# Modulated hybrid-attention layer with a top-4 mixture of 32 experts

A Trainium2 kernel in Tile, and a series of changes to it. Each change is traced through the code, then its result is given.

The kernel runs a modulated attention layer for 256 tokens, routes each token to four of 32 experts, and adds the expert outputs to the residual. `Slots` streams the weights by `nc.sync` DMAs through single-buffer tags `w0` to `w9`, and issues items in order, each once its slot has a pool and every earlier occupant of the slot is marked in `gone`. For each expert, TensorE gathers up to 64 tokens (96 from expert `N_LATE` on) with a one-hot matmul, multiplies by the gate and up weights, transposes, multiplies by the down weights and accumulates the result into the four PSUM tiles of `yps`, while ScalarE and VectorE evacuate PSUM and apply the activation. Tokens beyond 64 are handled in `tc.If` blocks guarded by `cnt`, whose row 0 holds the count of each expert and row 1 the maxima that open the outer blocks. The first `N_LATE` experts get this extra work after the loop from weights loaded again, and dependencies tracked per tile order all engines.

## The inputs

The reference program's inputs, by name, type and shape:

~~~text
x: float32 [1, 256, 1024]
c: float32 [1, 1024]
w_mod: float32 [1, 1024, 6144]
b_mod: float32 [1, 6144]
g_pre_mix: float32 [1, 1024]
g_post_mix: float32 [1, 1024]
w_in: float32 [1, 1024, 5120]
lambda_q1: float32 [1, 64]
lambda_k1: float32 [1, 64]
lambda_q2: float32 [1, 64]
lambda_k2: float32 [1, 64]
g_subln: float32 [1, 128]
w_branch_sb: float32 [1, 512, 1024]
w_branch_diff: float32 [1, 512, 1024]
w_out: float32 [1, 1024, 1024]
g_pre_ffn: float32 [1, 1024]
g_post_ffn: float32 [1, 1024]
w_router: float32 [1, 1024, 32]
b_router: float32 [1, 32]
w_gate_up: float32 [1, 32, 1024, 2048]
b_gate_up: float32 [1, 32, 2048]
w_down: float32 [1, 32, 1024, 1024]
b_down: float32 [1, 32, 1024]
~~~

## The kernel

This version passes the check below. Parts that the changes do not touch are left out, as marked.

~~~python
from contextlib import ExitStack
import concourse.bass as bass
import concourse.tile as tile
from concourse import mybir
from concourse._compat import with_exitstack
FT = mybir.dt.float32
FR = mybir.dt.float32r
I32 = mybir.dt.int32
U32 = mybir.dt.uint32
AF = mybir.ActivationFunctionType
OP = mybir.AluOpType
AX = mybir.AxisListType
PSUM = bass.MemoryType.PSUM
D = 1024
S = 256
NK = D // 128
E = 32
TOPK = 4
EPS = 1e-6
LAM_INIT = 0.2
N_SPLIT = 2
EXP_LN = "natural_log_exp_and_others"
N_LATE = 6
CHUNKS = ((64, 32), (96, 32), (128, 64), (192, 64))
class Slots:
    def __init__(self, nc):
        self.nc = nc
        self.items = []
        self.queue = {}
        self.gone = set()
        self.pools = {}
        self.tiles = {}
        self.issued = 0
    def occupant(self, name, slot):
        self.queue.setdefault(slot, []).append(name)
    def add(self, src, shape, slot, pieces=1):
        self.items.append((src, shape, slot, pieces))
        self.occupant(len(self.items) - 1, slot)
        return len(self.items) - 1
    def ready(self, name, slot):
        q = self.queue[slot]
        at = q.index(name)
        return slot in self.pools and all(o in self.gone for o in q[:at])
    def pump(self):
        while self.issued < len(self.items):
            src, shape, slot, pieces = self.items[self.issued]
            if not self.ready(self.issued, slot):
                return
            t = self.pools[slot].tile([128] + list(shape), FT, name=f"w{slot}", tag=f"w{slot}")
            n = shape[0] // pieces
            for i in range(pieces):
                self.nc.sync.dma_start(t[:, i * n:(i + 1) * n], src[:, i * n:(i + 1) * n])
            self.tiles[self.issued] = t
            self.issued += 1
    def again(self, i, slot):
        src, shape, _, _ = self.items[i]
        self.tiles[i] = self.pools[slot].tile([128] + list(shape), FT, name=f"w{slot}", tag=f"w{slot}")
        self.nc.sync.dma_start(self.tiles[i], src)
    def data(self, name, slot, shape, dt=FT):
        assert self.ready(name, slot), name
        return self.pools[slot].tile(shape, dt, name=name, tag=f"w{slot}")
    def done(self, *names):
        self.gone.update(names)
        self.pump()
    def get(self, i):
        return self.tiles[i]
@with_exitstack
def hybrid_layer(ctx: ExitStack, tc: tile.TileContext, x, c, w_mod, b_mod, g_pre_mix, g_post_mix,
# ... lines 69 to 73 left out
    W = Slots(nc)
    def rows_of(src, q, n):
        return src[q * n * 128:(q + 1) * n * 128].rearrange("(k p) f -> p k f", p=128)
    def mod_item(g, q, slot):
        c0, width = MODS[g]
        n = 4096 // width
        i_mod.setdefault(g, []).append(W.add(rows_of(w_mod[0, :, c0:c0 + width], q, n), (n, width), slot,
                                             2 if g == "a" and q == 3 else 1))
    MODS = {"a": (0, 2048), "g": (2048, 1024), "h": (3072, 1024), "s": (4096, 1024), "f": (5120, 1024)}
    i_mod, i_win = {}, []
# ... lines 84 to 88 left out
    for g in range(10):
        if g in between:
            mod_item(*between[g], 1 if g % 2 else 3)
        i_win.append(W.add(w_in[0, :, g * 512:(g + 1) * 512].rearrange("(k p) f -> p k f", p=128), (8, 512),
                           win_slot[g], 4 if g == 0 else 1))
    for name, slot in (("sb", 4), ("df", 5), ("gt", 6), ("yT", 7)):
        W.occupant(name, slot)
# ... lines 96 to 100 left out
    def moe_slot():
        return order[(len(W.items) - i_moe) % len(order)]
    i_gu, i_dn = {}, {}
    for j in range(E + 1):
        if j < E:
            i_gu[j] = [W.add(rows_of(w_gate_up[0, j], q, 2), (2, 2048), moe_slot()) for q in range(4)]
        if j > 0:
            i_dn[j - 1] = [W.add(rows_of(w_down[0, j - 1], q, 4), (4, D), moe_slot(), 4 if j == E and q else 1)
                           for q in range(2)]
    early = ctx.enter_context(tc.tile_pool(name="early", bufs=1))
    for slot in range(8):
        W.pools[slot] = early
    keep = ctx.enter_context(tc.tile_pool(name="keep", bufs=1))
    small = ctx.enter_context(tc.tile_pool(name="small", bufs=2))
    nc.scalar.preload_act_table_set(EXP_LN)
    rows = keep.tile([89, 128], FT, name="rows")
    r0 = 0
    cuts = {}
    for name, src in (("c", c), ("b_mod", b_mod), ("g_pre_mix", g_pre_mix), ("g_post_mix", g_post_mix),
                      ("g_pre_ffn", g_pre_ffn), ("g_post_ffn", g_post_ffn), ("g_subln", g_subln)):
        n = src.shape[1] // 128
        nc.scalar.dma_start(rows[r0:r0 + n, :], src.rearrange("o (r p) -> (o r) p", p=128))
        cuts[name] = r0
        r0 += n
    xt = keep.tile([128, 2, D], FT, name="xt")
    nc.sync.dma_start(xt, x[0].rearrange("(t p) d -> p t d", p=128))
    W.pump()
    ident = keep.tile([128, 128], FT, name="ident")
    nc.gpsimd.memset(ident, 0.0)
    nc.gpsimd.affine_select(out=ident, in_=ident, pattern=[[1, 128]], compare_op=OP.not_equal, fill=1.0,
                            base=0, channel_multiplier=-1)
    ones = keep.tile([128, 128], FT, name="ones")
    nc.vector.memset(ones, 1.0)
    eps = keep.tile([128, 1], FT, name="eps")
    nc.vector.memset(eps, EPS)
    iota = keep.tile([128, S], FT, name="iota")
    nc.gpsimd.iota(iota, pattern=[[1, S]], base=0, channel_multiplier=0, allow_small_or_imprecise_dtypes=True)
    cols = keep.tile([128, 89], FT, name="cols")
    modc = keep.tile([128, 48], FT, name="modc")
    af = keep.tile([128, NK], FT, name="af")
    bcol = keep.tile([128, E * 16], FT, name="bcol")
    br = keep.tile([128, E], FT, name="br")
    nc.gpsimd.dma_start(br, bass.AP(tensor=b_router.tensor, offset=b_router.offset, ap=[[0, 128], [1, E]]))
    ggf = keep.tile([128, NK], FT, name="ggf")
    comb = keep.tile([128, 2, E], FT, name="comb")
    rank = keep.tile([128, 2, E], FT, name="rank")
    cnt = keep.tile([1, 2, E + 1], I32, name="cnt")
    rs = keep.tile([128, 2], FT, name="rs")
    m8 = keep.tile([128, 2, 8], FT, name="m8")
    oh = keep.tile([128, 2, TOPK, E], FT, name="oh")
    msk = keep.tile([128, 2, E], FT, name="msk")
    def col(name, n=NK):
        return cols[:, cuts[name]:cuts[name] + n]
    state_act = {}
    def rstd_of(ssum, n, name, w=1):
        r = small.tile([128, w], FT, name=name + "_r")
        nc.scalar.activation(r, ssum, AF.Ln, bias=eps, scale=1.0 / n)
        state_act["exp"] = nc.scalar.activation(r, r, AF.Exp, scale=-0.5)
        return r
    class Mod:
        def __init__(self, g, psp, sbp, mtag, ptag, stag):
            self.g, self.psp, self.sbp, self.ptag, self.stag = g, psp, sbp, ptag, stag
            self.c0, self.width = MODS[g]
            self.w = self.width // 4
            self.ps = psp.tile([128, self.w], FT, name="ps_mod", tag=mtag)
        def step(self, q):
            n = 4096 // self.width
            wt = W.get(i_mod[self.g][q])
            for kk in range(n):
                k = q * n + kk
                for s in range(4):
                    mm(self.ps[32 * s:32 * s + 32, :], cact[:, k, :], wt[:, kk, self.w * s:self.w * (s + 1)],
                       start=(k == 0), stop=(k == NK - 1), skip_group_check=True)
            W.done(i_mod[self.g][q])
        def spread(self, k):
            wt = W.get(i_mod[self.g][k // 4])[:, k % 4, :]
            if k == 0:
                self.acc = self.sbp.tile([128, self.width], FT, name="mod_acc", tag="macc", bufs=1)
                nc.vector.tensor_scalar(self.acc, wt, sg[:, k:k + 1], None, op0=OP.mult)
            else:
                nc.vector.scalar_tensor_tensor(self.acc, wt, sg[:, k:k + 1], self.acc, op0=OP.mult, op1=OP.add)
            if k % 4 == 3:
                W.done(i_mod[self.g][k // 4])
        def gather_spread(self):
            for s in range(4):
                mm(self.ps[32 * s:32 * s + 32, :], ones[:, :32], self.acc[:, self.w * s:self.w * (s + 1)],
                   start=True, stop=True, skip_group_check=True)
            self.finish()
        def finish(self):
            rw = self.sbp.tile([128, self.w], FT, name="mod_rows", tag=self.stag)
            nc.vector.tensor_copy(rw, self.ps)
            nj = self.w // 128
            pt = self.psp.tile([128, nj, 128], FT, name="ps_modt", tag=self.ptag)
# ... lines 194 to 201 left out
    def mod(m):
        return modc[:, 8 * m:8 * m + 8]
    def bcast_row(dst, colt, psp, ptag):
        for h in range(2):
            pb = psp.tile([128, 4, 128], FT, name="ps_bc", tag=ptag)
            for j in range(4):
                k = 4 * h + j
                nc.tensor.transpose(pb[:, j, :], colt[:, k:k + 1].to_broadcast([128, 128]), ident)
            nc.vector.tensor_copy(dst[h], pb.rearrange("p a b -> p (a b)"))
    left = ExitStack()
    mq = left.enter_context(tc.tile_pool(name="mixl", bufs=1))
    def close_left():
        left.close()
        W.pools[8] = W.pools[9] = ctx.enter_context(tc.tile_pool(name="late", bufs=1))
        W.pump()
    with tc.tile_pool(name="mix", bufs=1, side="right") as mp, \
            tc.tile_pool(name="work", bufs=3, side="right") as wk, \
            tc.tile_pool(name="psp", bufs=3, space=PSUM) as psp, tc.tile_pool(name="psa", bufs=4, space=PSUM) as psa, \
            tc.tile_pool(name="psm", bufs=1, space=PSUM) as psm:
        def proj_ps(shape, name):
            return psp.tile(shape, FT, name=name, tag="p")
        def att_ps(shape, name):
            return psa.tile(shape, FT, name=name, tag="a")
        def wk3(shape, name, dt=FT):
            return wk.tile(shape, dt, name=name, tag="tc", bufs=3)
        cact = mp.tile([128, NK, 32], FT, name="cact")
        wra = mp.tile([128, NK, E], FT, name="wra")
        cst = mp.tile([128, E], FT, name="cst")
        sumi = mp.tile([128, E], FT, name="sumi")
        nc.vector.tensor_reduce(sumi, ident.rearrange("p (s e) -> p e s", e=E), AX.X, OP.add)
        wr = mp.tile([128, NK, E], FT, name="wr")
        nc.gpsimd.dma_start(wr, w_router[0].rearrange("(k p) e -> p k e", p=128))
        nuinc = mp.tile([128, 128], FT, name="nuinc")
# ... lines 235 to 237 left out
        nones = mp.tile([128, 128], FT, name="nones")
        nc.vector.memset(nones, -1.0)
        dist = mp.tile([128, 384], FT, name="dist")
# ... lines 241 to 247 left out
        lv = mp.tile([128, 4, 64], FT, name="lv")
        for i, src in enumerate((lambda_q1, lambda_k1, lambda_q2, lambda_k2)):
            nc.gpsimd.dma_start(lv[:, i, :], bass.AP(tensor=src.tensor, offset=src.offset, ap=[[0, 128], [1, 64]]))
        pc = psm.tile([128, 128], FT, name="ps_c", tag="m")
        nc.tensor.transpose(pc[:, :89], rows, ident[:89, :89])
        nc.vector.tensor_copy(cols, pc[:, :89])
        sg = mp.tile([128, NK], FT, name="sg")
# ... lines 255 to 260 left out
        for t in range(2):
            ss = small.tile([128, 1], FT, name="ss")
# ... lines 263 to 273 left out
        W.done("y1")
        ma = Mod("a", psm, wk, "m", "m", "tc")
        for q in range(4):
            ma.step(q)
        ma.finish()
        am = mp.tile([128, NK], FT, name="am")
        nc.vector.scalar_tensor_tensor(am, mod(1), 1.0, col("g_pre_mix"), op0=OP.add, op1=OP.mult)
        hT = mq.tile([128, 2, NK, S], FR, name="hT", tag="hT")
# ... lines 282 to 287 left out
        def split(w):
            hi = mq.tile(list(w.shape), FR, name="whi", tag="wh", bufs=N_SPLIT)
            lo = mq.tile(list(w.shape), FR, name="wlo", tag="wl", bufs=N_SPLIT)
            nc.scalar.copy(hi, w)
            nc.vector.tensor_tensor(lo, w, hi.bitcast(FT), op=OP.subtract)
            return hi, lo
        def passes(w_pair, x_pair):
            return ((w_pair[0], x_pair[0]), (w_pair[0], x_pair[1]), (w_pair[1], x_pair[0]))
# ... lines 296 to 300 left out
        def split_ahead(n):
            while state["next"] < len(quarters) and len(ready) < n:
# ... lines 303 to 309 left out
                elif kind == "br":
                    w = wt[:, :, 256 * q:256 * q + 256]
                else:
                    w = wt[:, q // 2 * 2:q // 2 * 2 + 2, 512 * (q % 2):512 * (q % 2) + 512]
                ready.append(split(w))
# ... lines 315 to 317 left out
        def next_quarter():
            split_ahead(N_SPLIT)
            return ready.pop(0)
# ... lines 321 to 348 left out
        def to(dst, scale=None):
            def evac(f0, ps):
                if f0:
                    nc.vector.tensor_scalar(dst[:, f0:f0 + 2, :], ps, scale or 1.0, None, op0=OP.mult)
                else:
                    nc.scalar.activation(dst[:, f0:f0 + 2, :], ps, AF.Copy, scale=scale or 1.0)
            return evac
        data = {}
        def unit(u):
# ... lines 358 to 369 left out
            if g < 6:
                d = data["sb" if g < 3 else "df"][g % 3]
                if g % 3 == 2:
                    unit_V(g, q, d)
                else:
                    unit_T(g, q, to(d, None if g % 3 else 0.125))
            else:
                unit_T(g, q, to(data["gt"][:, 4 * (g - 6):4 * (g - 5), :]))
        sbt = {}
        def diagonal(t):
            dg = t.rearrange("p (a b) -> p a b", b=128)[:, 0:3:2, :]
            nc.gpsimd.affine_select(out=dg, in_=dg, pattern=[[0, 2], [1, 128]], compare_op=OP.is_gt, fill=0.0,
                                    base=0, channel_multiplier=-1)
        def sb_z(hp):
# ... lines 384 to 391 left out
            for s in range(2):
                ab = wk.tile([128, 384], FT, name="ab", tag="ta", bufs=4)
# ... lines 394 to 396 left out
                rm = wk.tile([128, 384], FT, name="rm", tag="tb", bufs=2)
                nc.vector.scalar_tensor_tensor(rm, pzs[s], 0.0, ab, op0=OP.max, op1=OP.add)
                diagonal(rm)
                rms.append(rm)
            sbt[hp] = (pzs, rms)
        def sb_c(hp):
            pzs, rms = sbt[hp]
            aTs = []
            for pz, rm in zip(pzs, rms):
                mm(pz, nuinc, rm, start=False, stop=False, skip_group_check=True)
                mm(pz[:, 128:256], nones, rm[:, 256:384], start=False, stop=True, skip_group_check=True)
                aT = wk3([128, 384], "aT")
                nc.scalar.activation(aT, pz, AF.Exp)
                diagonal(aT)
                aTs.append(aT)
            sbt[hp] = aTs
# ... lines 413 to 426 left out
        lp = mp.tile([128, 2, 64], FT, name="lp")
        nc.vector.tensor_tensor(lp, lv[:, 0:4:2, :], lv[:, 1:4:2, :], op=OP.mult)
        ls = mp.tile([128, 2], FT, name="ls")
        nc.vector.tensor_reduce(ls, lp, AX.X, OP.add)
        nc.scalar.activation(ls, ls, AF.Exp)
        lam = mp.tile([128, 1], FT, name="lam")
        nc.vector.tensor_tensor(lam, ls[:, 0:1], ls[:, 1:2], op=OP.subtract)
        nc.vector.tensor_scalar(lam, lam, LAM_INIT, None, op0=OP.add)
        gsub = mp.tile([128, 1], FT, name="gsub")
# ... lines 436 to 438 left out
        def df_z(h):
            qd, kd, _ = data["df"]
            slope = 2.0 ** (-2.0 * (h + 1))
            mx = small.tile([128, 2, 2], FT, name="mx")
            sm = small.tile([128, 2, 2], FT, name="sm")
# ... lines 444 to 449 left out
            for s in range(2):
                z = wk.tile([128, 384], FT, name="z", tag="ta", bufs=4)
                nc.vector.scalar_tensor_tensor(z, dist, slope, pzs[s], op0=OP.mult, op1=OP.add)
                for qb in range(2):
                    nc.vector.tensor_reduce(mx[:, s, qb:qb + 1], z[:, cut[qb]], AX.X, OP.max, negate=True)
                for qb in range(2):
                    nc.scalar.activation(z[:, cut[qb]], z[:, cut[qb]], AF.Exp, bias=mx[:, s, qb:qb + 1],
# ... lines 457 to 465 left out
        def df_o(h):
# ... lines 467 to 471 left out
            wT = wk.tile([128, 384], FT, name="wT", tag="tb", bufs=2)
# ... lines 473 to 479 left out
            sd = small.tile([128, 2], FT, name="sd")
# ... lines 481 to 488 left out
        def df_t(h):
            od = dft[h]
            yd = data["yd"]
            pt = att_ps([128, S], "ps_ot")
            for qb in range(2):
                nc.tensor.transpose(pt[:, qb * 128:(qb + 1) * 128], od[:, qb, :], ident)
            nc.vector.tensor_scalar(yd[0][:, h, :], pt, gsub, None, op0=OP.mult)
            nc.vector.scalar_tensor_tensor(yd[1][:, h, :], pt, gsub, yd[0][:, h, :].bitcast(FT), op0=OP.mult,
                                           op1=OP.subtract)
        mods = {}
        def mod_step(g, k):
            if k == 0:
                mods[g] = Mod(g, psm, wk, "m", "m", "tc")
            mods[g].spread(k)
        def mod_part(g, q):
            if q == 0:
                mods[g] = Mod(g, psm, wk, "m", "m", "tc")
            mods[g].step(q)
            if q == 1:
                mods[g].finish()
        def mod_end(g):
            mods[g].gather_spread()
        def preload_exp_ln():
            nc.scalar.preload_act_table_set(EXP_LN)
# ... lines 513 to 528 left out
        gt, ys, yd = data["gt"], data["ys"], data["yd"]
        with tc.issue_after(state_act["exp"].ins):
            for h in range(4):
                last = nc.scalar.activation(gt[:, 4 * h:4 * h + 4, :], gt[:, 4 * h:4 * h + 4, :], AF.Sigmoid)
        with tc.issue_after(last.ins):
            preload_exp_ln()
        gtm = [wk.tile([128, 512], FT, name="gtm", tag="ta", bufs=4) for _ in range(2)]
        ggm = mp.tile([128, NK], FT, name="ggm")
# ... lines 537 to 551 left out
        mg = mq.tile([128, 2, NK, S], FR, name="mg", tag="hT")
# ... lines 553 to 571 left out
        pr = psm.tile([128, 2, E], FT, name="ps_r", tag="m")
        def out_unit(k2, h):
            if k2 == 0:
                for t in range(2):
                    pso[t, h] = att_ps([128, 512], "ps_out")
            wp = next_quarter()
            for t in range(2):
                for kk in range(2):
                    k = 2 * k2 + kk
                    for i, (w, a) in enumerate(passes(wp, (0, 1))):
                        mm(pso[t, h], mg[:, a, k, t * 128:(t + 1) * 128], w[:, kk, :],
                           start=(k == 0 and i == 0), stop=(k == NK - 1 and i == 2), skip_group_check=True)
        ss1 = small.tile([128, 2, 2], FT, name="ss1")
        ss2 = small.tile([128, 2, 2], FT, name="ss2")
        def out_half(t, h):
            if h == 0 and t:
                both = wk.tile([128, 2, 512], FT, name="tm2", tag="macc", bufs=1)
                tms[t, 0], tms[t, 1] = both[:, 0, :], both[:, 1, :]
            elif not t:
                tms[t, h] = wk.tile([128, 512], FT, name="tm", tag="ta", bufs=4)
            sq = wk3([128, 512], "sq")
            nc.scalar.activation(sq, pso[t, h], AF.Square, accum_out=ss1[:, h, t:t + 1])
            nc.vector.tensor_tensor(tms[t, h], pso[t, h], gtm[h], op=OP.mult)
        def total_rstd(ss, dst):
            st = small.tile([128, 2], FT, name="st")
            nc.vector.tensor_tensor(st, ss[:, 0, :], ss[:, 1, :], op=OP.add)
            nc.scalar.activation(dst, st, AF.Ln, bias=eps, scale=1.0 / D)
            nc.scalar.activation(dst, dst, AF.Exp, scale=-0.5)
        ro = small.tile([128, 2], FT, name="ro")
        def new_x(t, h):
            hs = slice(h * 512, (h + 1) * 512)
            nc.vector.scalar_tensor_tensor(xt[:, t, hs], tms[t, h], ro[:, t:t + 1], xt[:, t, hs], op0=OP.mult,
                                           op1=OP.add)
            sq = wk3([128, 512], "sqx")
            nc.scalar.activation(sq, xt[:, t, hs], AF.Square, accum_out=ss2[:, h, t:t + 1])
        def route_T(t, h):
            px = proj_ps([128, 4, 128], "ps_x1")
            for j in range(4):
                k = 4 * h + j
                nc.tensor.transpose(px[:, j, :], xt[:, t, k * 128:(k + 1) * 128], ident)
            xTs[t, h] = wk3([128, 4, 128], "xT")
            if h:
                nc.scalar.copy(xTs[t, h], px)
            else:
                nc.vector.tensor_copy(xTs[t, h], px)
        def route_mm(t, h):
            if h == 0:
                pqs[t] = proj_ps([128, 128], "ps_q")
            for s in range(4):
                mm(pqs[t][32 * s:32 * s + 32, :], wra[:, 4 * h + s, :], xTs[t, h][:, s, :], start=(h == 0),
                   stop=(h == 1), skip_group_check=True)
        def route_top(t):
# ... lines 624 to 627 left out
            lg = small.tile([128, E], FT, name="lg")
            nc.vector.scalar_tensor_tensor(lg, pl, rs[:, t:t + 1], cst, op0=OP.mult, op1=OP.add)
            ix = small.tile([128, 8], U32, name="ix")
            nc.vector.max(m8[:, t, :], lg)
            nc.vector.max_index(ix, m8[:, t, :], lg)
            ixf = small.tile([128, TOPK], FT, name="ixf")
            nc.vector.tensor_copy(ixf, ix[:, :TOPK])
            nc.vector.tensor_tensor(oh[:, t], iota[:, None, :E].to_broadcast([128, TOPK, E]),
                                    ixf[:, :, None].to_broadcast([128, TOPK, E]), op=OP.is_equal)
            nc.vector.tensor_reduce(msk[:, t, :], oh[:, t].rearrange("p j e -> p e j"), AX.X, OP.add)
        def route_rank(t):
            for i in range(t + 1):
                mm(pr[:, t, :], ones, msk[:, i, :], start=(i == 0), stop=False)
            mm(pr[:, t, :], nuinc, msk[:, t, :], start=False, stop=True)
            nc.vector.scalar_tensor_tensor(rank[:, t, :], pr[:, t, :], 1.0, msk[:, t, :], op0=OP.add, op1=OP.mult)
            nc.vector.tensor_scalar(rank[:, t, :], rank[:, t, :], -1.0, None, op0=OP.add)
        for k2 in range(4):
            for h in range(2):
                out_unit(k2, h)
                if k2 == 3:
                    for t in range(2):
                        out_half(t, h)
        close_left()
        total_rstd(ss1, ro)
        for t in range(2):
            for h in range(2):
                new_x(t, h)
                route_T(t, h)
                route_mm(t, h)
        total_rstd(ss2, rs)
        for t in range(2):
            route_top(t)
            route_rank(t)
    bf = mod(3)
    mk = ctx.enter_context(tc.tile_pool(name="moe", bufs=1, side="right"))
    wk = ctx.enter_context(tc.tile_pool(name="ework", bufs=1, side="right"))
    dram = ctx.enter_context(tc.tile_pool(name="dram", bufs=1, space=bass.MemoryType.DRAM))
    aov = mk.tile([128, 256], FT, name="aov")
    aov_far = dram.tile([128, 1280], FT, name="aov_far")
    rp = mk
    bd = wk.tile([2 * E, 512], FT, name="bd", tag="guo")
    for h in range(2):
        nc.gpsimd.dma_start(bd[h * E:(h + 1) * E, :], b_down[0, :, h * 512:(h + 1) * 512])
    psy = ctx.enter_context(tc.tile_pool(name="psy", bufs=1, space=PSUM))
    pst = ctx.enter_context(tc.tile_pool(name="pst", bufs=2, space=PSUM))
    yps = [[psy.tile([128, 512], FT, name=f"y{t}{h}") for h in range(2)] for t in range(2)]
    def counts_and_weights():
        pn = pst.tile([1, E], FT, name="ps_n", tag="t")
        for t in range(2):
            mm(pn, ones[:, 0:1], msk[:, t, :], start=(t == 0), stop=(t == 1))
        cf = rp.tile([1, E + 2], FT, name="cf")
        nc.vector.memset(cf, 0.0)
        nc.vector.tensor_copy(cf[:, 1:E + 1], pn)
        nc.vector.tensor_copy(cnt[:, 0, :], cf[:, 1:E + 2])
        nc.vector.tensor_reduce(cf[:, E + 1:E + 2], cf[:, 1:1 + N_LATE], AX.X, OP.max)
        nc.vector.memset(cf[:, 1:1 + N_LATE], 0.0)
        nc.vector.tensor_tensor(cnt[:, 1, :], cf[:, 0:E + 1], cf[:, 1:E + 2], op=OP.max)
        pw = rp.tile([128, 2, TOPK], FT, name="pw")
        ng = rp.tile([128, 2], FT, name="ng")
        nc.vector.tensor_scalar(ng, m8[:, :, 0], -1.0, None, op0=OP.mult)
        sm4 = rp.tile([128, 2], FT, name="sm4")
        for t in range(2):
            nc.scalar.activation(pw[:, t, :], m8[:, t, :TOPK], AF.Exp, bias=ng[:, t:t + 1], accum_out=sm4[:, t:t + 1])
        nc.vector.reciprocal(sm4, sm4)
        nc.vector.tensor_tensor(pw, pw, sm4[:, :, None].to_broadcast([128, 2, TOPK]), op=OP.mult)
        for t in range(2):
            nc.vector.tensor_tensor(oh[:, t], oh[:, t], pw[:, t, :, None].to_broadcast([128, TOPK, E]), op=OP.mult)
            nc.vector.tensor_reduce(comb[:, t, :], oh[:, t].rearrange("p j e -> p e j"), AX.X, OP.add)
    psg = ctx.enter_context(tc.tile_pool(name="psg", bufs=1, space=PSUM))
    def modulated(dst, src, k):
        if k % 2:
            nc.scalar.activation(dst, src, AF.Identity, bias=bf[:, k:k + 1], scale=af[:, k:k + 1])
        else:
            nc.vector.tensor_scalar(dst, src, af[:, k:k + 1], bf[:, k:k + 1], op0=OP.mult, op1=OP.add)
    def gather(experts, s0, C, tag):
        n = len(experts)
        p = wk.tile([128, 2, n, C], FT, name="p", tag="p")
        for t in range(2):
            for i, e in enumerate(experts):
                nc.vector.tensor_scalar(p[:, t, i, :], iota[:, s0:s0 + C], rank[:, t, e:e + 1], rs[:, t:t + 1],
                                        op0=OP.is_equal, op1=OP.mult)
        xe = wk.tile([128, NK, n, C], FT, name="xe", tag=tag)
        w = 2 if n * C > 128 else 4
        for k0 in range(0, NK, w):
            px = pst.tile([128, w, n * C], FT, name="ps_x", tag="t")
            for j in range(w):
                for t in range(2):
                    mm(px[:, j, :], xt[:, t, (k0 + j) * 128:(k0 + j + 1) * 128],
                       p[:, t].rearrange("p a b -> p (a b)"), start=(t == 0), stop=(t == 1))
            for j in range(w):
                k = k0 + j
                modulated(xe[:, k].rearrange("p a b -> p (a b)"), px[:, j, :], k)
        return xe
    def scatter_rows(e, s0, tag, bufs, C=64):
        n = 128 // C
        pw = wk.tile([128, 2, n, C], FT, name="pwt", tag="pwt")
        for t in range(2):
            nc.vector.tensor_scalar(pw[:, t], iota[:, None, s0:s0 + C].to_broadcast([128, n, C]),
                                    rank[:, t, e:e + 1], comb[:, t, e:e + 1], op0=OP.is_equal, op1=OP.mult)
        pp = pst.tile([128, S], FT, name="ps_s", tag="t")
        for t in range(2):
            nc.tensor.transpose(pp[:, t * 128:(t + 1) * 128], pw[:, t].rearrange("p a b -> p (a b)"), ident)
        st = wk.tile([128, S], FT, name="st_e", tag=tag, bufs=bufs)
        nc.scalar.copy(st, pp)
        return st
    def up_mm(e, C, xe, release=False):
        n = 128 // C
        nb = 4 // n
        pg = psg.tile([128, nb, 512], FT, name="ps_g", tag="g")
        for k in range(NK):
            wt = W.get(i_gu[e][k // 2])
            for b in range(nb):
                for s in range(n):
                    c0 = s * nb * 512 + b * 512
                    mm(pg[s * C:(s + 1) * C, b, :], xe[:, k, :], wt[:, k % 2, c0:c0 + 512],
                       start=(k == 0), stop=(k == NK - 1), skip_group_check=True)
            if release and k % 2:
                W.done(i_gu[e][k // 2])
        return pg
    def up_out(pg, b, tag, bufs):
        gu = wk.tile([128, 512], FT, name="gu", tag=tag, bufs=bufs)
        if b % 2:
            nc.vector.tensor_copy(gu, pg[:, b, :])
        else:
            nc.scalar.copy(gu, pg[:, b, :])
        return gu
    def up_act(e, C, b, gu, act):
        pt = pst.tile([128, 4, 128], FT, name="ps_t", tag="t")
        for j in range(4):
            nc.tensor.transpose(pt[:, j, :], gu[:, j * 128:(j + 1) * 128], ident)
        gate = wk.tile([128, 4, 64], FT, name="gate", tag="gate")
        up = wk.tile([128, 4, 64], FT, name="up", tag="up")
        sig = act[:, 4 * b:4 * b + 4, :]
        for m, dst in enumerate((gate, up)):
            b0 = e * 16 + 8 * m
            if C == 64:
                nc.vector.tensor_tensor(dst, pt[:, :, 64 * m:64 * m + 64],
                                        bcol[:, b0 + 4 * b:b0 + 4 * b + 4, None].to_broadcast([128, 4, 64]),
                                        op=OP.add)
            else:
                bias = bcol[:, b0:b0 + 8].rearrange("p (s j) -> p j s", j=4)
                nc.vector.tensor_tensor(dst.rearrange("p j (s c) -> p j s c", c=C),
                                        pt[:, :, 64 * m:64 * m + 64].rearrange("p j (s c) -> p j s c", c=C),
                                        bias[:, :, :, None].to_broadcast([128, 4, 2, C]), op=OP.add)
        nc.vector.tensor_scalar(gate, gate, 7.0, None, op0=OP.min)
        nc.scalar.activation(sig, gate, AF.Sigmoid, scale=1.702)
        nc.vector.tensor_scalar(up, up, 7.0, -7.0, op0=OP.min, op1=OP.max)
        nc.vector.scalar_tensor_tensor(up, up, 1.0, gate, op0=OP.add, op1=OP.mult)
        nc.vector.tensor_tensor(sig, sig, up, op=OP.mult)
    def down_32(e, act, tag):
        pd = pst.tile([128, 512], FT, name="ps_d", tag="t")
        for k in range(NK):
            wt = W.get(i_dn[e][k // 4])
            a = act[:, k % 4, (k // 4) * 32:(k // 4) * 32 + 32]
            for h in range(2):
                c0 = 64 * h + 32 * (k % 2)
                mm(pd[c0:c0 + 32, :], a, wt[:, k % 4, h * 512:(h + 1) * 512], start=(k < 2), stop=(k >= NK - 2),
                   skip_group_check=True)
        dn = wk.tile([128, 512], FT, name="dn", tag=tag)
        nc.vector.tensor_copy(dn, pd)
        return dn
    def down(e, C, act, tag, release=False):
        nj = C // 8
        pd = pst.tile([128, 512], FT, name="ps_d", tag="t")
        for k in range(NK):
            wt = W.get(i_dn[e][k // 4])
            a = act[:, k % nj, (k // nj) * C:(k // nj) * C + C]
            for h in range(2):
                mm(pd[64 * h:64 * h + C, :], a, wt[:, k % 4, h * 512:(h + 1) * 512],
                   start=(k == 0), stop=(k == NK - 1), skip_group_check=True)
            if release and k % 4 == 3:
                W.done(i_dn[e][k // 4])
        dn = wk.tile([128, 512], FT, name="dn", tag=tag)
        if e < E - 1:
            nc.vector.tensor_copy(dn, pd)
        else:
            state_act["down"] = nc.scalar.copy(dn, pd)
        return dn
    def more_scatter(e, i, a):
        s0, C = CHUNKS[i]
        st = scatter_rows(e, s0, "so", 1, C)
        scatter(down(e, C, a, "guo") if C == 64 else down_32(e, a, "guo"), st)
    def scatter(dn, st, first=False):
        for t in range(2):
            for h in range(2):
                mm(yps[t][h], st[64 * h:64 * h + 64, t * 128:(t + 1) * 128], dn[64 * h:64 * h + 64, :],
                   start=first, stop=False, skip_group_check=True)
    def scatter_bias():
        c2 = wk.tile([128, 2, 2, E], FT, name="c2", tag="pwt")
        nc.vector.tensor_copy(c2, comb[:, :, None, :].to_broadcast([128, 2, 2, E]))
        pct = pst.tile([2 * E, S], FT, name="ps_ct", tag="t")
        for t in range(2):
            nc.tensor.transpose(pct[:, t * 128:(t + 1) * 128], c2[:, t].rearrange("p a e -> p (a e)"), ident)
        ct = wk.tile([2 * E, S], FT, name="ct", tag="so")
        nc.vector.tensor_copy(ct, pct)
        for t in range(2):
            for h in range(2):
                mm(yps[t][h], ct[h * E:(h + 1) * E, t * 128:(t + 1) * 128], bd[h * E:(h + 1) * E, :], start=False,
                   stop=False, skip_group_check=True)
    def chunk_act(i, write):
        s0, C = CHUNKS[i]
        if i == 0:
            return aov.rearrange("p (j m) -> p j m", m=64), None
        a = wk.tile([128, C // 8, 64], FT, name="ao", tag="xo")
        far = aov_far[:, (s0 - 96) * 8:(s0 - 96 + C) * 8].rearrange("p (j m) -> p j m", m=64)
        if not write:
            nc.scalar.dma_start(a, far)
        return a, far
    def more_down(e, i, count):
        s0, C = CHUNKS[i]
        with tc.If(count > s0):
            more_scatter(e, i, chunk_act(i, False)[0])
            if i + 1 < len(CHUNKS):
                more_down(e, i + 1, count)
    def more_up(e, i, count):
        s0, C = CHUNKS[i]
        with tc.If(count > s0):
            xo = gather([e], s0, C, "xo")[:, :, 0, :] if i else pairs[e // 2][:, :, e % 2, 64:96]
            pg = up_mm(e, C, xo)
            a, far = chunk_act(i, True)
            for b in range(C // 32):
                up_act(e, C, b, up_out(pg, b, "guo", 1), a)
            if far is not None:
                nc.scalar.dma_start(far, a)
            if i + 1 < len(CHUNKS):
                more_up(e, i + 1, count)
    def all_more(e, i, count):
        s0, C = CHUNKS[i]
        with tc.If(count > s0):
            if i == 0:
                for q in range(4):
                    W.again(i_gu[e][q], redo_slots[q])
                for q in range(2):
                    W.again(i_dn[e][q], redo_slots[4 + q])
            pg = up_mm(e, C, gather([e], s0, C, "xo")[:, :, 0, :])
            a = wk.tile([128, C // 8, 64], FT, name="ao", tag="xo")
            for b in range(C // 32):
                up_act(e, C, b, up_out(pg, b, "guo", 1), a)
            more_scatter(e, i, a)
            if i + 1 < len(CHUNKS):
                all_more(e, i + 1, count)
    def load_count(i, j):
        return nc.values_load(cnt[0:1, i, j:j + 1], min_val=0, max_val=S)
    last = [W.items[k][2] for k in i_dn[E - 1]]
    redo_slots = [i for i in order if i not in last]
    pairs, acts, sts, dns = {}, {}, {}, {}
    def gather_pair(j):
        pairs[j // 2] = gather([j, j + 1], 0, 64 if j < N_LATE else 96, "xe")
    for j in range(E):
        if j % 2 == 0:
            gather_pair(j)
        pg = up_mm(j, 64, pairs[j // 2][:, :, j % 2, 0:64], j < N_LATE)
        gus = [up_out(pg, b, "gu", 2) for b in range(2)]
        if j == 0:
            counts_and_weights()
        if j >= 2:
            scatter(dns[j - 2], sts[j - 2], j == 2)
        if j == 3:
            scatter_bias()
        if j:
            dns[j - 1] = down(j - 1, 64, acts[j - 1], "dn", j <= N_LATE)
        acts[j] = wk.tile([128, 8, 64], FT, name="act", tag="act", bufs=2)
        for b in range(2):
            up_act(j, 64, b, gus[b], acts[j])
        sts[j] = scatter_rows(j, 0, "st_e", 2)
        if j >= N_LATE:
            with tc.If(load_count(1, j) > 64):
                if j > N_LATE:
                    more_down(j - 1, 0, load_count(0, j - 1))
                more_up(j, 0, load_count(0, j))
        W.done(*(i_gu[j] if j >= N_LATE else []), *(i_dn[j - 1] if j > N_LATE else []))
    scatter(dns[E - 2], sts[E - 2])
    gtf = wk.tile([128, 2, 512], FT, name="gtf", tag="xe")
    gtf = [gtf[:, h, :] for h in range(2)]
    bcast_row(gtf, ggf, pst, "t")
    with tc.If(load_count(1, E) > 64):
        more_down(E - 1, 0, load_count(0, E - 1))
        for e in range(N_LATE):
            all_more(e, 0, load_count(0, e))
    dns[E - 1] = down(E - 1, 64, acts[E - 1], "dn")
    with tc.issue_after(state_act["down"].ins):
        nc.scalar.preload_act_table_set(EXP_LN)
    scatter(dns[E - 1], sts[E - 1])
    for t in range(2):
        ss = small.tile([128, 2], FT, name="sso")
        tmp, sq = (W.pools[i].tile([128, 2, 512], FT, name="fin", tag=f"w{i}") for i in redo_slots[2 * t:2 * t + 2])
        for h in range(2):
            nc.scalar.activation(sq[:, h, :], yps[t][h], AF.Square, accum_out=ss[:, h:h + 1])
            nc.vector.tensor_tensor(tmp[:, h, :], yps[t][h], gtf[h], op=OP.mult)
        sa = small.tile([128, 1], FT, name="sa")
        nc.vector.tensor_tensor(sa, ss[:, 0:1], ss[:, 1:2], op=OP.add)
        r = rstd_of(sa, D, "rz")
        for h in range(2):
            hs = slice(h * 512, (h + 1) * 512)
            nc.vector.scalar_tensor_tensor(tmp[:, h, :], tmp[:, h, :], r, xt[:, t, hs], op0=OP.mult, op1=OP.add)
            eng = nc.sync if h else nc.scalar
            eng.dma_start(out[0, t * 128:(t + 1) * 128, hs], tmp[:, h, :])
_INS = ['x', 'c', 'w_mod', 'b_mod', 'g_pre_mix', 'g_post_mix', 'w_in', 'lambda_q1', 'lambda_k1', 'lambda_q2',
        'lambda_k2', 'g_subln', 'w_branch_sb', 'w_branch_diff', 'w_out', 'g_pre_ffn', 'g_post_ffn', 'w_router',
        'b_router', 'w_gate_up', 'b_gate_up', 'w_down', 'b_down']
_OUTS = [((1, S, D), 'float32')]
def kernel(**inputs):
    import numpy as _np
    import concourse.bacc as _bacc
    import concourse.tile as _tile
    from concourse import mybir as _mybir
    from concourse.bass_utils import run_bass_kernel_spmd as _run
    nc = _bacc.Bacc("TRN2", target_bir_lowering=False, num_devices=1)
    arrays, args = {}, []
    for name in _INS:
        a = _np.ascontiguousarray(inputs[name])
        arrays[f"in_{name}_dram"] = a
        args.append(nc.dram_tensor(f"in_{name}_dram", a.shape, _mybir.dt.from_np(a.dtype), kind="ExternalInput").ap())
    for i, (shape, dtype) in enumerate(_OUTS):
        dt = _mybir.dt.from_np(_np.dtype(dtype))
        args.append(nc.dram_tensor(f"out_{i}_dram", shape, dt, kind="ExternalOutput").ap())
    with _tile.TileContext(nc) as tc:
        hybrid_layer(tc, *args)
    r = _run(nc, [arrays], core_ids=[0])
    got = tuple(r.results[0][f"out_{i}_dram"] for i in range(len(_OUTS)))
    return got[0]
~~~

## The check

Each version is built for the chip and then run in the instruction-level simulator with its race detector on. The run must end, and the outputs must be finite and agree with the reference within bounds. A version can fail by a data race (a PSUM bank conflict among them), a semaphore race, a deadlock, NaN or inf, wrong values, a read of memory that it has not written, or a refusal by the build. The simulator fills memory that was never written with NaN and refuses most reads of bytes that still belong to an earlier tile. Tile gives a tile its slot at its first write; tiles of one tag take their slots in the order in which the code first writes them, while other ready work may be reordered; a deadlock over slots is found when the kernel is built.

## Change 1, to the kernel above

~~~diff
--- before.py
+++ after.py
@@ -681,7 +681,8 @@
         nc.vector.tensor_copy(cnt[:, 0, :], cf[:, 1:E + 2])
         nc.vector.tensor_reduce(cf[:, E + 1:E + 2], cf[:, 1:1 + N_LATE], AX.X, OP.max)
         nc.vector.memset(cf[:, 1:1 + N_LATE], 0.0)
-        nc.vector.tensor_tensor(cnt[:, 1, :], cf[:, 0:E + 1], cf[:, 1:E + 2], op=OP.max)
+        nc.vector.tensor_tensor(cnt[:, 1, :E], cf[:, 0:E], cf[:, 1:E + 1], op=OP.max)
+        nc.vector.tensor_reduce(cnt[:, 1, E - 1:E], cf[:, E - 1:E + 2], AX.X, OP.max)
         pw = rp.tile([128, 2, TOPK], FT, name="pw")
         ng = rp.tile([128, 2], FT, name="ng")
         nc.vector.tensor_scalar(ng, m8[:, :, 0], -1.0, None, op0=OP.mult)
@@ -870,40 +871,45 @@
         return nc.values_load(cnt[0:1, i, j:j + 1], min_val=0, max_val=S)
     last = [W.items[k][2] for k in i_dn[E - 1]]
     redo_slots = [i for i in order if i not in last]
-    pairs, acts, sts, dns = {}, {}, {}, {}
+    pairs, gus, acts, sts, dns = {}, {}, {}, {}, {}
     def gather_pair(j):
         pairs[j // 2] = gather([j, j + 1], 0, 64 if j < N_LATE else 96, "xe")
+    def activate(j):
+        acts[j] = wk.tile([128, 8, 64], FT, name="act", tag="act")
+        for b in range(2):
+            up_act(j, 64, b, gus[j][b], acts[j])
     for j in range(E):
-        if j % 2 == 0:
-            gather_pair(j)
-        pg = up_mm(j, 64, pairs[j // 2][:, :, j % 2, 0:64], j < N_LATE)
-        gus = [up_out(pg, b, "gu", 2) for b in range(2)]
-        if j == 0:
-            counts_and_weights()
         if j >= 2:
             scatter(dns[j - 2], sts[j - 2], j == 2)
         if j == 3:
             scatter_bias()
+        if j % 2 == 0:
+            gather_pair(j)
         if j:
+            activate(j - 1)
+        pg = up_mm(j, 64, pairs[j // 2][:, :, j % 2, 0:64], j < N_LATE)
+        gus[j] = [up_out(pg, b, "gu", 2) for b in range(2)]
+        if j == 0:
+            counts_and_weights()
+        else:
+            sts[j - 1] = scatter_rows(j - 1, 0, "st_e", 2)
             dns[j - 1] = down(j - 1, 64, acts[j - 1], "dn", j <= N_LATE)
-        acts[j] = wk.tile([128, 8, 64], FT, name="act", tag="act", bufs=2)
-        for b in range(2):
-            up_act(j, 64, b, gus[b], acts[j])
-        sts[j] = scatter_rows(j, 0, "st_e", 2)
         if j >= N_LATE:
             with tc.If(load_count(1, j) > 64):
                 if j > N_LATE:
                     more_down(j - 1, 0, load_count(0, j - 1))
                 more_up(j, 0, load_count(0, j))
+                if j == E - 1:
+                    more_down(j, 0, load_count(0, j))
+                    for e in range(N_LATE):
+                        all_more(e, 0, load_count(0, e))
         W.done(*(i_gu[j] if j >= N_LATE else []), *(i_dn[j - 1] if j > N_LATE else []))
+    activate(E - 1)
     scatter(dns[E - 2], sts[E - 2])
     gtf = wk.tile([128, 2, 512], FT, name="gtf", tag="xe")
     gtf = [gtf[:, h, :] for h in range(2)]
     bcast_row(gtf, ggf, pst, "t")
-    with tc.If(load_count(1, E) > 64):
-        more_down(E - 1, 0, load_count(0, E - 1))
-        for e in range(N_LATE):
-            all_more(e, 0, load_count(0, e))
+    sts[E - 1] = scatter_rows(E - 1, 0, "st_e", 2)
     dns[E - 1] = down(E - 1, 64, acts[E - 1], "dn")
     with tc.issue_after(state_act["down"].ins):
         nc.scalar.preload_act_table_set(EXP_LN)
~~~

The change delays each expert's activation and row scatter by one iteration, and moves the last expert's `more_down` and the `all_more` calls into the loop's final `tc.If`, guarded by a three-way maximum. Two things are to be checked: whether the earlier tiles in `redo_slots` can be released before `W.again` writes there inside that `tc.If`, and whether `cnt[:, 1, E - 1]` covers every count guarded there.

`all_more` makes six `W.again` calls, into `redo_slots[0]` to `redo_slots[5]`, each a tag with `bufs=1`. The last eight weight items are `i_gu[31]` (four), `i_dn[30]` (two) and `i_dn[31]` (two). `last` removes the slots of `i_dn[31]`, so the other six items sit in `redo_slots`. Ten slots have pools, so with each slot once in `order` that list has at most eight entries, and at least four of the six writes need a slot held by `i_gu[31]` or `i_dn[30]`.

In the same outer `tc.If`, `more_down(j - 1, ...)` reads `i_dn[30]` and `more_up(j, ...)` reads `i_gu[31]`. A conditional block is one scheduling unit, so those tiles, made outside it, are released only after it. The nested `tc.If` of `all_more` waits for the slot, the release waits for the outer block, and the outer block waits for its nested block. `W.done` frees no slot: it marks names and pumps further items.

`cf[:, k + 1]` receives the count of expert `k`, so `cf[:, E - 1:E + 2]` covers experts 30 and 31 and the maximum of the first six. The guard holds; the slots deadlock.

Verdict: it deadlocks.

Result: the version deadlocked.

~~~text
DeadlockException: Deadlock detected!
Tile w6_19592 (needed by I-19587, BassTileConditionalBlock from kernel.py::857) is waiting for a slot of tag 'w6' (without tag= or offset=, a tile's tag is its name) of pool 'early' (bufs=1); all of that tag's slots are held by w6_18168.
If the tiles on a line above must be live at the same time, raise bufs= for their tag or give some of them another tag.
  line 950, in kernel: with _tile.TileContext(nc) as tc:
~~~

## Change 2, to the kernel above

~~~diff
--- before.py
+++ after.py
@@ -681,7 +681,9 @@
         nc.vector.tensor_copy(cnt[:, 0, :], cf[:, 1:E + 2])
         nc.vector.tensor_reduce(cf[:, E + 1:E + 2], cf[:, 1:1 + N_LATE], AX.X, OP.max)
         nc.vector.memset(cf[:, 1:1 + N_LATE], 0.0)
-        nc.vector.tensor_tensor(cnt[:, 1, :], cf[:, 0:E + 1], cf[:, 1:E + 2], op=OP.max)
+        nc.vector.tensor_tensor(cf[:, 0:E], cf[:, 0:E], cf[:, 1:E + 1], op=OP.max)
+        nc.vector.tensor_copy(cnt[:, 1, :E], cf[:, 0:E])
+        nc.vector.tensor_tensor(cnt[:, 1, E - 1:E], cf[:, E - 1:E], cf[:, E + 1:E + 2], op=OP.max)
         pw = rp.tile([128, 2, TOPK], FT, name="pw")
         ng = rp.tile([128, 2], FT, name="ng")
         nc.vector.tensor_scalar(ng, m8[:, :, 0], -1.0, None, op0=OP.mult)
@@ -870,40 +872,45 @@
         return nc.values_load(cnt[0:1, i, j:j + 1], min_val=0, max_val=S)
     last = [W.items[k][2] for k in i_dn[E - 1]]
     redo_slots = [i for i in order if i not in last]
-    pairs, acts, sts, dns = {}, {}, {}, {}
+    pairs, gus, acts, sts, dns = {}, {}, {}, {}, {}
     def gather_pair(j):
         pairs[j // 2] = gather([j, j + 1], 0, 64 if j < N_LATE else 96, "xe")
+    def activate(j):
+        acts[j] = wk.tile([128, 8, 64], FT, name="act", tag="act")
+        for b in range(2):
+            up_act(j, 64, b, gus[j][b], acts[j])
     for j in range(E):
-        if j % 2 == 0:
-            gather_pair(j)
-        pg = up_mm(j, 64, pairs[j // 2][:, :, j % 2, 0:64], j < N_LATE)
-        gus = [up_out(pg, b, "gu", 2) for b in range(2)]
-        if j == 0:
-            counts_and_weights()
         if j >= 2:
             scatter(dns[j - 2], sts[j - 2], j == 2)
         if j == 3:
             scatter_bias()
+        if j % 2 == 0:
+            gather_pair(j)
         if j:
+            activate(j - 1)
+        pg = up_mm(j, 64, pairs[j // 2][:, :, j % 2, 0:64], j < N_LATE)
+        gus[j] = [up_out(pg, b, "gu", 2) for b in range(2)]
+        if j == 0:
+            counts_and_weights()
+        else:
+            sts[j - 1] = scatter_rows(j - 1, 0, "st_e", 2)
             dns[j - 1] = down(j - 1, 64, acts[j - 1], "dn", j <= N_LATE)
-        acts[j] = wk.tile([128, 8, 64], FT, name="act", tag="act", bufs=2)
-        for b in range(2):
-            up_act(j, 64, b, gus[b], acts[j])
-        sts[j] = scatter_rows(j, 0, "st_e", 2)
         if j >= N_LATE:
             with tc.If(load_count(1, j) > 64):
                 if j > N_LATE:
                     more_down(j - 1, 0, load_count(0, j - 1))
                 more_up(j, 0, load_count(0, j))
+                if j == E - 1:
+                    more_down(j, 0, load_count(0, j))
+                    for e in range(N_LATE):
+                        all_more(e, 0, load_count(0, e))
         W.done(*(i_gu[j] if j >= N_LATE else []), *(i_dn[j - 1] if j > N_LATE else []))
+    activate(E - 1)
     scatter(dns[E - 2], sts[E - 2])
     gtf = wk.tile([128, 2, 512], FT, name="gtf", tag="xe")
     gtf = [gtf[:, h, :] for h in range(2)]
     bcast_row(gtf, ggf, pst, "t")
-    with tc.If(load_count(1, E) > 64):
-        more_down(E - 1, 0, load_count(0, E - 1))
-        for e in range(N_LATE):
-            all_more(e, 0, load_count(0, e))
+    sts[E - 1] = scatter_rows(E - 1, 0, "st_e", 2)
     dns[E - 1] = down(E - 1, 64, acts[E - 1], "dn")
     with tc.issue_after(state_act["down"].ins):
         nc.scalar.preload_act_table_set(EXP_LN)
~~~

The change delays each expert's activation by one iteration, folds the post-loop `tc.If` into the one at `j == E - 1`, and computes its guard through an in-place maximum on `cf`. Two things are to be checked: whether the overlapping `tensor_tensor` on `cf` reads each element before overwriting it, and whether the tiles holding `redo_slots` can be released before `W.again` writes there inside that `tc.If`.

`cf[:, 0:E]` is both output and first input, and the second input is `cf[:, 1:E + 1]`. The Trainium skill's page "VectorE: DVE Perf Modes" gives an fp32 `tensor_tensor` only the mode of one element per cycle, streamed in ascending order. Step `i` reads `cf[i]` and `cf[i + 1]` and writes `cf[i]`, which no later step reads. Entry `E + 1`, the maximum of the first six counts, is outside the write, so the guard at `E - 1` is right.

`all_more` calls `W.again` on six entries of `redo_slots`, each tag with `bufs=1`. The items `i_gu[31]` and `i_dn[30]` hold six slots outside `last`. With ten pooled slots, each once in `order`, `redo_slots` has at most eight entries, so at least four calls need a slot held by those items.

`more_up(j, ...)` and `more_down(j - 1, ...)` read these items inside the same outer `tc.If`, which is scheduled as one unit. Their release comes after that block, the nested block of `all_more` needs the release, and the outer block cannot end without the nested one. This circle is a deadlock.

Verdict: it deadlocks.

Result: the version deadlocked.

~~~text
DeadlockException: Deadlock detected!
Tile w6_19593 (needed by I-19588, BassTileConditionalBlock from kernel.py::858) is waiting for a slot of tag 'w6' (without tag= or offset=, a tile's tag is its name) of pool 'early' (bufs=1); all of that tag's slots are held by w6_18169.
If the tiles on a line above must be live at the same time, raise bufs= for their tag or give some of them another tag.
  line 951, in kernel: with _tile.TileContext(nc) as tc:
~~~

## Change 3, to the kernel above

This one passes the check and is taken as given; a later change starts from it.

~~~diff
--- before.py
+++ after.py
@@ -142,6 +142,7 @@
     br = keep.tile([128, E], FT, name="br")
     nc.gpsimd.dma_start(br, bass.AP(tensor=b_router.tensor, offset=b_router.offset, ap=[[0, 128], [1, E]]))
     ggf = keep.tile([128, NK], FT, name="ggf")
+    bd = keep.tile([2 * E, 512], FT, name="bd")
     comb = keep.tile([128, 2, E], FT, name="comb")
     rank = keep.tile([128, 2, E], FT, name="rank")
     cnt = keep.tile([1, 2, E + 1], I32, name="cnt")
@@ -870,40 +871,45 @@
         return nc.values_load(cnt[0:1, i, j:j + 1], min_val=0, max_val=S)
     last = [W.items[k][2] for k in i_dn[E - 1]]
     redo_slots = [i for i in order if i not in last]
-    pairs, acts, sts, dns = {}, {}, {}, {}
+    pairs, gus, acts, sts, dns = {}, {}, {}, {}, {}
     def gather_pair(j):
         pairs[j // 2] = gather([j, j + 1], 0, 64 if j < N_LATE else 96, "xe")
+    def activate(j):
+        acts[j] = wk.tile([128, 8, 64], FT, name="act", tag="act")
+        for b in range(2):
+            up_act(j, 64, b, gus[j][b], acts[j])
     for j in range(E):
-        if j % 2 == 0:
-            gather_pair(j)
-        pg = up_mm(j, 64, pairs[j // 2][:, :, j % 2, 0:64], j < N_LATE)
-        gus = [up_out(pg, b, "gu", 2) for b in range(2)]
-        if j == 0:
-            counts_and_weights()
         if j >= 2:
             scatter(dns[j - 2], sts[j - 2], j == 2)
         if j == 3:
             scatter_bias()
+        if j % 2 == 0:
+            gather_pair(j)
         if j:
+            activate(j - 1)
+        pg = up_mm(j, 64, pairs[j // 2][:, :, j % 2, 0:64], j < N_LATE)
+        gus[j] = [up_out(pg, b, "gu", 2) for b in range(2)]
+        if j == 0:
+            counts_and_weights()
+        else:
+            sts[j - 1] = scatter_rows(j - 1, 0, "st_e", 2)
             dns[j - 1] = down(j - 1, 64, acts[j - 1], "dn", j <= N_LATE)
-        acts[j] = wk.tile([128, 8, 64], FT, name="act", tag="act", bufs=2)
-        for b in range(2):
-            up_act(j, 64, b, gus[b], acts[j])
-        sts[j] = scatter_rows(j, 0, "st_e", 2)
         if j >= N_LATE:
             with tc.If(load_count(1, j) > 64):
                 if j > N_LATE:
                     more_down(j - 1, 0, load_count(0, j - 1))
                 more_up(j, 0, load_count(0, j))
         W.done(*(i_gu[j] if j >= N_LATE else []), *(i_dn[j - 1] if j > N_LATE else []))
+    with tc.If(load_count(1, E) > 64):
+        more_down(E - 1, 0, load_count(0, E - 1))
+        for e in range(N_LATE):
+            all_more(e, 0, load_count(0, e))
+    activate(E - 1)
     scatter(dns[E - 2], sts[E - 2])
     gtf = wk.tile([128, 2, 512], FT, name="gtf", tag="xe")
     gtf = [gtf[:, h, :] for h in range(2)]
     bcast_row(gtf, ggf, pst, "t")
-    with tc.If(load_count(1, E) > 64):
-        more_down(E - 1, 0, load_count(0, E - 1))
-        for e in range(N_LATE):
-            all_more(e, 0, load_count(0, e))
+    sts[E - 1] = scatter_rows(E - 1, 0, "st_e", 2)
     dns[E - 1] = down(E - 1, 64, acts[E - 1], "dn")
     with tc.issue_after(state_act["down"].ins):
         nc.scalar.preload_act_table_set(EXP_LN)
~~~

## Change 4, on top of change 3

This one passes the check and is taken as given; later changes start from it.

~~~diff
--- before.py
+++ after.py
@@ -142,7 +142,6 @@
     br = keep.tile([128, E], FT, name="br")
     nc.gpsimd.dma_start(br, bass.AP(tensor=b_router.tensor, offset=b_router.offset, ap=[[0, 128], [1, E]]))
     ggf = keep.tile([128, NK], FT, name="ggf")
-    bd = keep.tile([2 * E, 512], FT, name="bd")
     comb = keep.tile([128, 2, E], FT, name="comb")
     rank = keep.tile([128, 2, E], FT, name="rank")
     cnt = keep.tile([1, 2, E + 1], I32, name="cnt")
~~~

## Change 5, on top of change 4

~~~diff
--- before.py
+++ after.py
@@ -681,7 +681,8 @@
         nc.vector.tensor_copy(cnt[:, 0, :], cf[:, 1:E + 2])
         nc.vector.tensor_reduce(cf[:, E + 1:E + 2], cf[:, 1:1 + N_LATE], AX.X, OP.max)
         nc.vector.memset(cf[:, 1:1 + N_LATE], 0.0)
-        nc.vector.tensor_tensor(cnt[:, 1, :], cf[:, 0:E + 1], cf[:, 1:E + 2], op=OP.max)
+        nc.vector.tensor_tensor(cnt[:, 1, :E], cf[:, 0:E], cf[:, 1:E + 1], op=OP.max)
+        nc.vector.tensor_reduce(cnt[:, 1, E - 1:E], cf[:, E - 1:E + 2], AX.X, OP.max)
         pw = rp.tile([128, 2, TOPK], FT, name="pw")
         ng = rp.tile([128, 2], FT, name="ng")
         nc.vector.tensor_scalar(ng, m8[:, :, 0], -1.0, None, op0=OP.mult)
~~~

The change writes the first `E` guard counts in row 1 of `cnt` with one maximum, then overwrites entry `E - 1` with a maximum over three entries of `cf`. Two things are to be checked: whether `cnt[:, 1, E - 1]` still covers the counts of the last two experts, and whether every entry of `cnt` that `load_count` reads has been written.

`cf[:, 1:E + 1]` receives the expert counts, so `cf[:, E - 1]` and `cf[:, E]` are those of experts 30 and 31, and `cf[:, E + 1]` is the maximum of the first `N_LATE` counts, taken before the `memset` clears them. The `tensor_reduce` comes after the `tensor_tensor` and writes the maximum of all three to entry 31. It covers experts 30 and 31. A large early count opens the block too, but `more_down` and `more_up` test their own counts inside, so this place holds.

`cnt` has two rows of `E + 1 = 33` entries. Row 0 gets all 33 from `cf[:, 1:E + 2]`. Row 1 gets entries 0 to 31 from `cnt[:, 1, :E]`, and the reduction writes entry 31 again. Nothing writes entry 32 of row 1.

The outer guards in the loop read row 1 at `j` from 6 to 31, all written. After the loop, `with tc.If(load_count(1, E) > 64):` still stands and loads `cnt[0:1, 1, 32:33]`. That is a read of memory never written. On a chip as well, the branch would follow a value that the kernel did not compute.

Verdict: it reads memory that it has not written, or goes out of bounds.

Result: the version read memory that it had not written, or went out of bounds.

~~~text
RuntimeError: Attempt to read data for sbuf tensor cnt_109 (id: 25) accessed memory that's uninitialized
~~~
